# A change to a kernel

A Trainium2 kernel in raw Bass. Each change is traced through the code before it is run; then its result is given, and at the end why.

## The inputs

From the reference program:

~~~python
D_MODEL = 2048
BATCH = 1
SEQ = 256
DEPTH = 2
DEC_BATCH = 1
DEC_SEQ = 32
PAST_LEN = 256
CHUNK = 64
N_MIXERS = 2
N_LRU_LAYERS = (DEPTH + 1) // 2
N_POOL_LAYERS = DEPTH // 2
D_RNN = D_MODEL
LRU_HEADS = 8
LRU_BLOCK = D_RNN // LRU_HEADS
CONV_WIDTH = 4
LRU_C = 8.0
POOL_WINDOWS = (2, 4, 8, 16)
POOL_GROUPS = 4
POOL_GROUP_DIM = D_MODEL // POOL_GROUPS
POOL_STATE = max(POOL_WINDOWS) - 1
MOE_GROUPS = 4
MOE_EXPERTS_PER_GROUP = 4
N_EXPERTS = MOE_GROUPS * MOE_EXPERTS_PER_GROUP
MOE_TOP_K = 2
D_EXPERT = 512
DEEPNORM_ALPHA = (2.0 * DEPTH) ** 0.25
DEEPNORM_BETA = (8.0 * DEPTH) ** -0.25
LN_EPS = 1e-5
kernel_name = "hawk_pool_hmoe_stream_step"
F32 = jnp.float32
~~~

The reference program's inputs, by name, type and shape:

~~~text
x_prompt: float32 [1, 256, 2048]
x_sample: float32 [1, 32, 2048]
state_lru_h: float32 [1, 1, 2048]
state_lru_conv: float32 [1, 1, 3, 2048]
state_pool: float32 [1, 1, 15, 2048]
lru_w_in: float32 [1, 2048, 4096]
lru_conv_w: float32 [1, 4, 2048]
lru_conv_b: float32 [1, 2048]
lru_w_a: float32 [1, 8, 256, 256]
lru_b_a: float32 [1, 8, 256]
lru_w_x: float32 [1, 8, 256, 256]
lru_b_x: float32 [1, 8, 256]
lru_lambda: float32 [1, 2048]
lru_w_out: float32 [1, 2048, 2048]
pool_w: float32 [1, 4, 512, 512]
pool_scale: float32 [1, 2048]
ln_g: float32 [2, 2, 2048]
ln_b: float32 [2, 2, 2048]
moe_router_g_w: float32 [2, 2048, 4]
moe_router_g_b: float32 [2, 4]
moe_router_e_w: float32 [2, 2048, 16]
moe_router_e_b: float32 [2, 16]
moe_w_gate_up: float32 [2, 16, 2048, 1024]
moe_w_down: float32 [2, 16, 512, 2048]
~~~

## The kernel

This version passes the check below. Parts that the changes do not touch are left out, as marked.

~~~python
import numpy as np
import concourse.bass as bass
from concourse import mybir
from contextlib import ExitStack
F32 = mybir.dt.float32
F32R = mybir.dt.float32r
I32 = mybir.dt.int32
ALU = mybir.AluOpType
ACT = mybir.ActivationFunctionType
AX = mybir.AxisListType
D = 2048
KD = D // 128
TP, TS = 256, 32
T = TP + TS
TILES = [(0, 128), (128, 128), (256, 32)]
# ... lines 16 to 20 left out
NG, NE = 4, 4
# ... lines 22 to 24 left out
ES = 64
# ... lines 26 to 33 left out
NSLOT, SLOT = 6, 4096
# ... lines 35 to 63 left out
ROW_BANK = (0, 1, 2, 3, 7, 5)
# ... lines 65 to 75 left out
TGP = TG + 1
# ... lines 77 to 90 left out
        self.eng, self.sem, self.n, self.i, self.per = eng, sem, 0, None, 0
# ... lines 92 to 102 left out
def encoder_step(nc, A, O):
    ctx = ExitStack()
    with ctx:
        def sb(name, shape, dt=F32):
            return ctx.enter_context(nc.sbuf_tensor(name, shape, dt))
        def sem(name):
            return ctx.enter_context(nc.semaphore(name))
        with nc.sbuf_tensor("ring_lo", [128, NSLOT, SLOT], F32R) as ring_lo:
            pass
        ring = sb("ring", [128, NSLOT, SLOT])
        xT = sb("xT", [128, KD, T])
        z = xT
        with nc.sbuf_tensor("ylo", [128, KD, T], F32R) as ylo:
            pass
        with nc.sbuf_tensor("gate_hi", [128, 3 * D], F32R) as gate_hi:
            pass
        xtok = sb("xtok", [128, 3, D])
        with nc.sbuf_tensor("uc_split", [128, 12 * TGP], F32R) as uc_split:
# ... lines 121 to 127 left out
        ident = sb("ident", [128, 128])
# ... lines 129 to 132 left out
        before = sb("before", [128, 128])
# ... lines 134 to 155 left out
        tstat = sb("tstat", [128, 3, 3])
        tvar, trstd, tnmr = [tstat[:, i, :] for i in range(3)]
# ... lines 158 to 177 left out
        src_now = sb("src_now", [128, 1], I32)
        dst_now = sb("dst_now", [128, 2], I32)
        gslot = sb("gslot", [128, NE])
        zstat = mean[:, 0:24].rearrange("p (a b) -> p a b", a=4)
        zmv = sb("zmv", [128, 2])
# ... lines 183 to 188 stand in the diff
            n = int(np.prod(shape))
            v = tensor[:, at:at + n]
            names = " ".join("abc"[:len(shape)])
            kw = {"abc"[i]: s for i, s in enumerate(shape[1:], 1)}
            return v.rearrange(f"p ({names}) -> p {names}", **kw) if len(shape) > 1 else v
# ... lines 194 to 200 stand in the diff
        xsel = carve(xsel_f, 0, KD, NE * ES)
        up = carve(work, 0, FE)
        act = carve(work, FE, 2, KF * W)
        sel = carve(work, 1280, NE, ES)
        spread_to = carve(work, 1536, NE, W)
        slot_iota = carve(work, 1920, WINS * W)
        slot_gate = carve(work, 2688, WINS * NE)
        slot_rank = carve(work, 2720, (WINS + 1) * NE)
        slot_tok = carve(work, 2756, WINS, 2)
        slot_f = carve(work, 2772, 2, WINS)
        members = carve(work, 2788, 3, NG + NG * NE)
# ... lines 212 to 217 stand in the diff
        pair = carve(arena, 3044, 3, 16)
        th = carve(arena, 0, FE)
        P = carve(arena, FE, 3, WINS * W)
        XS, ZS = xtok[0:W, 0, :], xtok[0:W, 1, :]
        prow = carve(sqm, 0, 3, 128)
        xTf = xT[:, :, :].rearrange("p k t -> p (k t)")
        ln_row = [xTf[0:W, i * D:(i + 1) * D] for i in range(2)]
        res_row = [ln_row, [arena[0:W, FE:FE + D], xtok[0:W, 2, :]]]
# ... lines 226 to 229 left out
        UC, GG, GS, TR, TX, AA = [carve(arena, i * 2 * TGP, 2, TGP)[:, :, 0:TG] for i in range(6)]
        UC_all = carve(arena, 0, 2, TGP)
        UC_lo, UC_hi = [carve(uc_split, i * 2 * TGP, 2, TGP) for i in (3, 5)]
        gates_hi = gate_hi[:, KD * T:KD * T + 1024]
        TL = carve(sqm, 0, 2, TG)
        sq_last = [sqm[:, 0:T], sqm[:, T:2 * T], uext[:, 0, 0:T], uext[:, 1, 0:T]]
        sq_of = {0: [arena[:, i * T:(i + 1) * T] for i in range(KD - 4)] + sq_last, 2: sq_last * (KD // 4)}
        xtf = xtok[:, :, :].rearrange("p i d -> p (i d)")
        yT = carve(xtf, 0, KD, T)
        spare = xtf[:, D:3 * D]
        PX = PW + TP + PW + TS
        pext, pa, pb = [carve(xsel_f, i * 4 * PX, 4, PX) for i in range(3)]
        pdiff = [carve(work, 0, 4, T), carve(arena, D, 4, T)]
# ... lines 243 to 253 left out
        vself = sem("vself")
        tr_full = {i: sem(f"tr_full{i}") for i in (0, 1, 2)}
        tr_act = {i: sem(f"tr_act{i}") for i in (0, 1, 2)}
# ... lines 257 to 268 left out
        z_ready = {i: sem(f"z_ready{i}") for i in (0, 2)}
# ... lines 270 to 278 left out
        two = range(2)
# ... lines 280 to 286 left out
        route_ready = [sem(f"route_ready{i}") for i in two]
        th_ready = [sem(f"th_ready{i}") for i in two]
        gated = [sem(f"gated{i}") for i in two]
        sel_ready = [sem(f"sel_ready{i}") for i in two]
        act_ready = [sem(f"act_ready{i}") for i in two]
        last_ready = [sem(f"last_ready{i}") for i in two]
        vmoe = [sem(f"vmoe{i}") for i in two]
        x_out = [sem(f"x_out{i}") for i in two]
# ... lines 295 to 298 left out
        src_ready = [sem(f"src_ready{i}") for i in two]
        dst_ready = [sem(f"dst_ready{i}") for i in two]
        rows_in = [sem(f"rows_in{i}") for i in two]
        rows_turned = [sem(f"rows_turned{i}") for i in two]
        xsel_even = [sem(f"xsel_even{i}") for i in two]
        xsel_odd = [sem(f"xsel_odd{i}") for i in two]
        act_turned = [sem(f"act_turned{i}") for i in two]
        kept = [sem(f"kept{i}") for i in two]
# ... lines 307 to 321 stand in the diff
        pool_diff = sem("pool_diff")
        out_st = sem("out_st")
        w_in = A["lru_w_in"][0].rearrange("(k p) e -> p k e", p=128)
        w_a = A["lru_w_a"].rearrange("l h i j -> (l h i j)")
        w_x = A["lru_w_x"].rearrange("l h i j -> (l h i j)")
        w_out = A["lru_w_out"][0].rearrange("(k p) e -> p k e", p=128)
        pool_w = A["pool_w"][0].rearrange("g (k p) j -> g p k j", p=128)
        x_rows = [nc.dram_tensor(f"x_rows{l}", (T, D), F32).ap() for l in two]
        n_rows = nc.dram_tensor("n_rows", (T, D), F32).ap()
        gu_w = [A["moe_w_gate_up"][l].rearrange("e d f -> (e d f)") for l in two]
        dn_w = [A["moe_w_down"][l].rearrange("e f d -> (e f d)") for l in two]
# ... lines 333 to 341 left out
        def _(eng):
            xp, xs = A["x_prompt"][0], A["x_sample"][0]
            for i, (t0, m) in enumerate(TILES):
                src = xp[t0:t0 + m, :] if t0 < TP else xs
                eng.dma_start(xtok[0:m, i, :], src).then_inc(x_in[i], 16)
            def rows(v, src):
                r0, q = (v % 8) * KD, v // 8
                eng.dma_start(prow[r0:r0 + src.shape[0], q, :], src).then_inc(prm_in, 16)
# ... lines 350 to 355 left out
            def router_offsets():
                for l in two:
                    eng.dma_start(brow[0:4, l:l + 1], A["moe_router_g_b"][l].rearrange("(j o) -> j o", o=1)).then_inc(brow_in, 16)
                    eng.dma_start(brow[4:20, l:l + 1], A["moe_router_e_b"][l].rearrange("(j o) -> j o", o=1)).then_inc(brow_in, 16)
            def affine_and_zero_rows():
                for l in two:
# ... lines 362 to 364 left out
                for t0, m in TILES:
                    eng.dma_start(n_rows[t0:t0 + m, :].rearrange("t (a c) -> t a c", c=256),
                                  place[0:m, 0:256].unsqueeze(1).to_broadcast([m, D // 256, 256])).then_inc(back_in, 16)
# ... lines 368 to 372 left out
            for h in range(HEADS):
                for j in range(3):
# ... lines 375 to 390 left out
                    else:
                        for a, w in enumerate((w_a, w_x)):
                            src = w[h * (256 * 256):(h + 1) * (256 * 256)].rearrange("(k p j) -> p k j", k=2, p=128)
# ... lines 394 to 409 left out
            def window_loads(l, group, seq, base, first=False):
# ... lines 411 to 413 left out
                for kind, e in WINDOW_ORDER:
                    for c in range(CHUNKS_OF[kind]):
                        w, per_expert = (gu_w[l], D * 2 * FE) if kind == "gu" else (dn_w[l], FE * D)
                        at = snap(group * (NE * per_expert) + (e * per_expert + c * 128 * SLOT))
                        src = w[bass.ds(at, 128 * SLOT)].rearrange("(p f) -> p f", p=128)
                        if first and p == NSLOT:
                            eng.wait_ge(rows_in[l], 16)
                            eng.dma_start(spare, src).then_inc(spare_in, 16)
# ... lines 422 to 432 left out
                        eng.dma_start(ring_at(n), src).then_inc(ring_ready[slot_of(n)], 16)
                        p += 1
            extra = 0
            for l, base in enumerate((C_MOE0, C_MOE1)):
# ... lines 437 to 454 left out
                if l == 0:
# ... lines 456 to 460 left out
                    for c, landed in ((slice(0, D // 2), back_in), (slice(D // 2, D), back_late)):
                        for dst, (t0, m) in zip((xtok[:, 0, c], xtok[:, 2, c], xtok[W:128, 1, c]), TILES):
                            eng.dma_start(dst, n_rows[t0:t0 + m, c]).then_inc(landed, 16)
        @block.gpsimd
        def _(eng):
            eng.memset(ident[:, :], 0.0).then_inc(consts, 1)
# ... lines 467 to 470 left out
            eng.affine_select(out=ident[:, :], in_=ident[:, :], compare_op=ALU.not_equal, fill=1.0, base=0,
# ... lines 472 to 477 left out
            def moe(l):
                def fetch(turn):
                    eng.wait_ge(x_out[l], 48)
                    eng.wait_ge(src_ready[l], turn)
                    eng.indirect_dma_start(xtok[:, 0, :], None, x_rows[l], bass.IndirectOffsetOnAxis(src_now[:, 0:1], 0),
                                           bounds_check=T - 1, oob_is_err=False).then_inc(rows_in[l], 16)
                def put(turn=None):
                    if turn is None:
                        eng.wait_ge(rows_last[l], 1)
                    else:
                        eng.wait_ge(x_out[l], 48)
# ... lines 489 to 494 left out
                    else:
                        eng.indirect_dma_start(O["y_prompt"][0], bass.IndirectOffsetOnAxis(dst_now[0:W, 0:1], 0), ZS, None,
                                               bounds_check=TP - 1, oob_is_err=False).then_inc(rows_out[l], 16)
                        eng.indirect_dma_start(O["y_sample"][0], bass.IndirectOffsetOnAxis(dst_now[0:W, 1:2], 0), ZS, None,
                                               bounds_check=TS - 1, oob_is_err=False).then_inc(rows_out[l], 16)
                def window(turn, first=False):
                    if not first:
                        put(turn)
# ... lines 503 to 508 stand in the diff
                eng.wait_ge(route_ready[l], 1)
                n_win = eng.value_load(route_i[0:1, l, 0:1], min_val=NG, max_val=NG + MORE)
                with eng.Fori(FLAT + 2, n_win + 2) as turn:
                    window(turn)
                if l == 1:
# ... lines 514 to 525 left out
        def _(eng):
            for l in two:
# ... lines 528 to 534 left out
            def rows(v, src):
                r0, q = (v % 8) * KD, v // 8
                eng.dma_start(prow[r0:r0 + src.shape[0], q, :], src).then_inc(prm_in, 16)
# ... lines 538 to 542 left out
            def turn_in(n):
                q, t0 = n % 4, TILES[n // 4][0]
                eng.wait_ge(tr_full[0], n + 1)
                eng.activation(xT[:, 4 * q:4 * q + 4, t0:t0 + 128],
                               ps[:, IN_BANK[n], :].rearrange("p (k c) -> p k c", k=4), ACT.Copy).then_inc(tr_act[0], 1)
# ... lines 548 to 557 stand in the diff
            def high_part(p):
                n, at = ((p // PARTS_HEAD) * 3 + (p % PARTS_HEAD) // PARTS_CHUNK if p < PARTS_LRU else
                         C_OUT + (p - PARTS_LRU) // PARTS_CHUNK), p % PARTS_CHUNK
                if n == 0:
                    eng.wait_ge(first_in[at], 16)
                elif at == 0:
                    eng.wait_ge(ring_ready[slot_of(n)], ready_at(n))
                eng.wait_ge(parts_used, p + 1)
                eng.activation(whi[:, p % NPART, :], ring_at(n)[:, at * PART:(at + 1) * PART], ACT.Copy)\
                   .then_inc(hi_ready, 1)
            def high_of_x(q):
                eng.activation(yhi[:, 4 * q:4 * q + 4, 0:TP], xT[:, 4 * q:4 * q + 4, 0:TP], ACT.Copy).then_inc(xs_hi, 1)
            eng.wait_ge(tr_act[0], 3)
# ... lines 571 to 573 left out
            eng.activation(xT[:, :, TP:T], ps[:, TAIL_BANK, :].rearrange("p (k c) -> p k c", k=KD), ACT.Copy)\
               .then_inc(tr_act[0], 1)
            eng.wait_ge(tr_act[0], 4)
            eng.activation(yhi[:, :, TP:T], xT[:, :, TP:T], ACT.Copy).then_inc(xs_tail_hi, 1)
# ... lines 578 to 581 left out
            eng.wait_ge(tr_act[0], 5)
# ... lines 583 to 587 left out
            for a in range(2):
                eng.wait_ge(init_tr, 1 + a)
                eng.activation(wrT[:, :, a * 10:a * 10 + 10, :].rearrange("p l j k -> p j l k"),
                               ps[:, 2 + a, 0:320].rearrange("p (j l k) -> p j l k", j=10, l=2), ACT.Copy).then_inc(init_cp, 1)
            eng.wait_ge(init_tr, 3)
            eng.activation(poolpre[:, :, :].rearrange("p r k -> p (r k)"), ps[:, 7, 0:KD * PW], ACT.Copy)\
               .then_inc(init_cp, 1)
            eng.wait_ge(init_tr, 4)
            eng.activation(prmT[:, 0:336], ps[:, 5, 0:336], ACT.Copy).then_inc(init_cp, 1)
            eng.wait_ge(derived, 1)
            eng.activation(sp[1][:, :], sp[0][:, :], ACT.Exp, scale=-1.0).then_inc(lam_exp, 1)
            def gelu_tanh(h):
                eng.wait_ge(gin_ready, h + 1)
                eng.activation(GG[:, :, 0:T], GS[:, :, 0:T], ACT.Tanh, scale=0.7978845608028654)\
                   .then_inc(gtanh_ready, 1)
            for h in range(HEADS):
# ... lines 604 to 607 left out
                for b in range(2):
                    eng.activation(uext[:, b, CW - 1:CW - 1 + TP], ps[:, b, 0:TP], ACT.Copy)
                    eng.activation(uext[:, b, TP + 2 * (CW - 1):UX], ps[:, b, TP:T], ACT.Copy)\
                       .then_inc(u_copied, 1)
                for p in range(8, 12):
                    high_part(h * PARTS_HEAD + p)
                    if p == 8:
# ... lines 615 to 617 left out
                        eng.activation(gates_hi, ring_at(n)[:, 0:1024], ACT.Copy).then_inc(gates_hi_ready, 1)
                    if p == 9:
                        eng.wait_ge(uc_ready, h + 1)
                        eng.activation(UC_hi[:, :, :], UC_all[:, :, :], ACT.Copy).then_inc(uc_hi_ready, 1)
# ... lines 622 to 627 left out
                for b in range(2):
                    blk = h * 2 + b
                    eng.activation(TR[:, b, :], ps[:, 4 + b, 0:TG], ACT.Tanh, scale=0.5,
                                   bias=half_ba[:, bass.ds(blk, 1)])
                    last = eng.activation(TX[:, b, :], ps[:, 6 + b, 0:TG], ACT.Tanh, scale=0.5,
                                          bias=half_bx[:, bass.ds(blk, 1)])
                last.then_inc(ri_read, 1)
                eng.wait_ge(ri_read, h + 2)
                for b in range(2):
                    blk = h * 2 + b
                    c = c_lam[:, bass.ds(blk, 1)]
                    eng.activation(AA[:, b, :], TR[:, b, :], ACT.Exp, scale=c, bias=c)
                    last = eng.activation(TL[:, b, :], TR[:, b, :], ACT.Tanh, scale=c, bias=c)
# ... lines 641 to 644 left out
                eng.activation(TL[:, :, :], TL[:, :, :], ACT.Sqrt, scale=-1.0, bias=tiny[:, 0:1])\
                   .then_inc(mult_ready, 1)
            eng.wait_ge(head_done, HEADS + 1)
            eng.activation(yhi[:, 14:KD, :], yT[:, 14:KD, :], ACT.Copy).then_inc(yhi_ready, 1)
            def squares(n, blocks):
                for k in blocks:
                    eng.wait_ge(z_ready[n], k + 1)
# ... lines 652 to 659 left out
            def layer_norm(n):
                squares(n, range(12, KD))
                eng.wait_ge(stat_done[n], 1)
                eng.activation(msq[:, 0:T], ps[:, 6, 0:T], ACT.Copy).then_inc(sums_copied, 1)
                eng.wait_ge(var_ready[n], 1)
                eng.activation(trstd, tvar, ACT.Sqrt).then_inc(std_ready[n], 1)
            def moe(l):
                if l == 0:
                    eng.wait_ge(brow_in, 128)
# ... lines 669 to 677 stand in the diff
                eng.wait_ge(ex_in, 2 * l + 1)
                eng.activation(r4[1][:, :, :], r4[0][:, :, :], ACT.Exp).then_inc(ex_out, 1)
                eng.wait_ge(ex_in, 2 * l + 2)
                eng.activation(r1[3][:, :, :], r1[2][:, :, :], ACT.Exp).then_inc(ex_out, 1)
                if l == 0:
                    eng.wait_ge(cstT_full, 1)
                    eng.activation(cstT[:, :], ps[:, 6, 128:256], ACT.Copy).then_inc(cstT_ready, 1)
# ... lines 685 to 689 left out
                eng.wait_ge(x_out[l], 48)
                eng.wait_ge(rows_in[l], 16)
                if l == 0:
                    for dst, name in zip(res_row[0], ("ln_g", "ln_b")):
                        eng.dma_start(dst, A[name][0, 0:1, :].to_broadcast([W, D])).then_inc(ln_row_in, 16)
                if l == 1:
                    for i, name in enumerate(("ln_g", "ln_b")):
                        eng.dma_start(ln_row[i], A[name][1, 1:2, :].to_broadcast([W, D])).then_inc(ln_row_in, 16)
                base = C_MOE0 if l == 0 else C_MOE1
                def even_rows(w, q):
                    eng.wait_ge(rows_turned[l], w * PAIRS + (q + 1))
                    for b in range(2):
                        k = 2 * q + b
                        last = eng.activation(xsel[:, k, :], ps[:, 6, b * 256:(b + 1) * 256], ACT.Identity,
                                              scale=affine_of[:, l, 0, k:k + 1], bias=affine_of[:, l, 1, k:k + 1])
                    last.then_inc(xsel_even[l], 1)
                def take_last(used):
                    for r, c in enumerate(LAST_OF_BANK):
                        eng.wait_ge(parts_used, used - BANK_LEFT[r])
                        last = eng.activation(last_block[c * QB:(c + 1) * QB, :], ps[3 * QB:4 * QB, 2 + r, :], ACT.Copy)
# ... lines 710 to 713 left out
                def normalise(done, done_sem):
                    if l == 0:
                        eng.wait_ge(znorm_ready[l], done)
                        eng.activation(ZS, ZS, ACT.Identity, scale=zr[0:W, :], bias=zn[0:W, :]).then_inc(done_sem, 1)
                def window(w, first=False, own=False, ahead=False):
# ... lines 719 to 732 left out
                    eng.activation(spread_to[0:ES, :, :], ps[0:ES, 7, 0:NE * W].rearrange("p (e s) -> p e s", e=NE),
                                   ACT.Copy).then_inc(act_ready[l], 1)
                    for e in range(NE):
                        eng.wait_ge(parts_used, seq * PARTS_WIN + (parts0 + GU_END[e]))
                        eng.activation(th[0:ES, :], ps[0:ES, e % 2, :], ACT.Tanh, scale=0.5)
                        eng.activation(up[0:ES, :], ps[ES:2 * ES, e % 2, :], ACT.Copy).then_inc(th_ready[l], 1)
# ... lines 739 to 742 left out
                        eng.activation(act[:, e % 2, :], ps[:, 6 + e % 2, 0:KF * W], ACT.Copy).then_inc(act_ready[l], 1)
                        if e == 0 and first:
                            eng.wait_ge(places_done, l + 1)
                            eng.activation(places_raw, ps[:, 5, RAW_AT:RAW_AT + WINS * W // 4], ACT.Copy).then_inc(places_out, 1)
                        if e == 0 and first and l == 1:
                            eng.wait_ge(slots_full, 3 * l + 3)
                            eng.dma_start(res_row[1][0], A["ln_g"][1, 0:1, :].to_broadcast([W, D])).then_inc(ln_row_in, 16)
                            eng.wait_ge(parts_used, seq * PARTS_WIN + (parts0 + (NSLOT + 1) * PARTS_CHUNK))
                            eng.dma_start(res_row[1][1], A["ln_b"][1, 0:1, :].to_broadcast([W, D])).then_inc(ln_row_in, 16)
# ... lines 752 to 765 left out
                if l == 0:
                    act_extra.append(eng.snap(n_win - NG))
                    eng.wait_ge(znorm_ready[0], n_win)
                    for q in range(2):
                        c = slice(q * 512, (q + 1) * 512)
                        eng.activation(ZS[:, c], ZS[:, c], ACT.Identity, scale=zr[0:W, :], bias=zn[0:W, :])\
                           .then_inc(rows_last[0], 1)
                    for k in range(0, KD, 2):
                        eng.wait_ge(back_turned, k + 1)
                        g, b = (V_LNG + 1) * KD + k, (V_LNB + 1) * KD + k
                        eng.activation(xT[:, k, :], ps[:, BACK_BANK[k % 8], 0:T], ACT.Identity, scale=prmT[:, g:g + 1],
                                       bias=prmT[:, b:b + 1]).then_inc(x_ready[1], 1)
# ... lines 778 to 780 left out
            for q in range(4):
                eng.wait_ge(pst_full, q + 1)
                eng.activation(prow_out[:, q * 512:(q + 1) * 512], ps[0:PT, 4, :], ACT.Copy)\
# ... lines 784 to 788 left out
            eng.dma_start(O["pool_sample"][0, 0], prow_out[TS:PT, :]).then_inc(out_st, 16)
# ... lines 790 to 794 left out
        def _(eng):
            mm = nc.tensor.matmul
            eng.wait_ge(consts, 9)
            def turn_in(n):
                i, q = n // 4, n % 4
                for b in range(4):
                    k = 4 * q + b
                    last = nc.tensor.transpose(ps[:, IN_BANK[n], b * 128:(b + 1) * 128],
# ... lines 803 to 818 stand in the diff
                    nc.tensor.transpose(ps[:, 3, 0:128], ident[:, :], ident[:, :])
            stay_warm(14)
            eng.wait_ge(x_in[0], 16)
            for n in range(4):
                turn_in(n)
# ... lines 824 to 827 left out
            eng.wait_ge(tr_act[0], 1)
# ... lines 829 to 832 left out
            eng.wait_ge(tr_act[0], 2)
            for k in range(KD):
                last = nc.tensor.transpose(ps[:, TAIL_BANK, k * TS:(k + 1) * TS], xtok[0:TS, 2, k * 128:(k + 1) * 128],
                                           ident[0:TS, 0:TS])
            last.then_inc(tr_full[0], 1)
            eng.wait_ge(wr_in, 64)
            for a in range(2):
                for j in range(a * 10, a * 10 + 10):
                    src = wg_row[:, :, j] if j < 4 else we_row[:, :, j - 4]
                    last = nc.tensor.transpose(ps[:, 2 + a, (j % 10) * 32:(j % 10 + 1) * 32], src, ident[0:32, 0:32])
# ... lines 843 to 845 left out
            for a in range(2):
                last = nc.tensor.transpose(ps[:, 7, a * 120:(a + 1) * 120], pstrow[:, a, :], ident[0:120, 0:120])
# ... lines 848 to 850 left out
            for q in range(3):
                r = 128 if q < 2 else 80
                last = nc.tensor.transpose(ps[:, 5, q * 128:q * 128 + r], prow[0:r, q, :], ident[0:r, 0:r])
            last.then_inc(init_tr, 1)
            for h in range(HEADS):
                for j in range(2):
# ... lines 857 to 863 left out
                    for q in range(PARTS_CHUNK):
# ... lines 865 to 870 left out
                        for k in range(4 * q, 4 * q + 4):
                            for b in range(2):
# ... lines 873 to 875 left out
                                mm(o, hi, yhi[:, k, :], start=(k == 0), stop=False)
# ... lines 877 to 904 left out
            def sum_blocks(n, r):
# ... lines 906 to 913 left out
                elif n == 2:
# ... lines 915 to 917 left out
                for j in range(4):
                    at = (n // 2) * 20 * KD + 4 * r + j
                    last = mm(ps[32 * j:32 * (j + 1), 5, 0:T], wr_all[:, at:at + 31 * KD + 1:KD], z[:, 4 * r + j, :],
# ... lines 921 to 923 left out
            def total(n):
                eng.wait_ge(sums_copied, n + 2)
                for a, partial in enumerate((mean, msq)):
                    for i in range(3):
                        last = mm(ps[:, 7, 3 * a + i:3 * a + i + 1], partial[:, i * 128:(i + 1) * 128], ones[:, 0:1],
                                  start=True, stop=True)
                last.then_inc(stat_done[n], 1)
            for i in range(N_OUT):
                n = C_OUT + i
                if i >= 2:
                    eng.wait_ge(z_ready[0], 2 * (i - 1))
                if i == 1:
                    eng.wait_ge(router_ready, 1)
                    for l in two:
                        for a in range(2):
                            last = mm(ps[:, 5, 32 + (2 * l + a) * 20:32 + (2 * l + a + 1) * 20],
                                      scol[:, l, a:a + 1].to_broadcast([20, 128]), ident[0:20, 0:20], start=True, stop=True)
# ... lines 941 to 943 left out
                for q in range(PARTS_CHUNK):
# ... lines 945 to 948 left out
                    for k in range(4 * q, 4 * q + 4):
# ... lines 950 to 952 left out
                        for b in range(2):
# ... lines 954 to 956 left out
                            mm(o, hi, yhi[:, k, :], start=(k == 0), stop=False)
                            mm(o, hi, ylo[:, k, :], start=False, stop=False)
                            last = mm(o, lo, yhi[:, k, :], start=False, stop=(k == KD - 1))
                    last.then_inc(parts_used, 1)
            def stay_awake(n):
                for _ in range(n):
                    mm(ps[:, 2, 0:T], ones[:, :], prmT[:, 0:T], start=True, stop=True)
            def moe(l):
                eng.wait_ge(lgT_ready, l + 1)
                for i, (t0, m) in enumerate(TILES):
                    last = mm(ps[0:m, 6, i * 32:i * 32 + 20], lgT[:, t0:t0 + m], fold[:, :], start=True, stop=True)
# ... lines 968 to 973 stand in the diff
                mm(ps[:, 4, m:3 * m], ones[:, :], members[:, 0:2, :].rearrange("p i m -> p (i m)"), start=False, stop=False,
                   skip_group_check=True)
                mm(ps[:, 4, 2 * m:3 * m], ones[:, :], members[:, 0, :], start=False, stop=True, skip_group_check=True)\
                    .then_inc(cnt_done, 1)
                if l == 0:
                    eng.wait_ge(cst_done, 1)
                    nc.tensor.transpose(ps[:, 6, 128:256], cst[:, :, :].rearrange("p b j -> p (b j)"), ident[:, :])\
                        .then_inc(cstT_full, 1)
                base = C_MOE0 if l == 0 else C_MOE1
                def slots(at, m, c0):
                    for i in range(3):
                        last = mm(ps[0:W, 5, at:at + m], P[:, i, 0:W], vals[:, i, c0:c0 + m], start=(i == 0), stop=(i == 2))
                    last.then_inc(slots_full, 1)
                def places_of_all():
                    for i in range(3):
                        for c in range(4):
                            last = mm(ps[c * QB:(c + 1) * QB, 5, RAW_AT:RAW_AT + WINS * W // 4], vals[:, i, :],
# ... lines 991 to 993 left out
                def turn_places():
                    for h in range(WINS // 4):
                        last = nc.tensor.transpose(ps[0:W, 5, 64 + h * 128:64 + (h + 1) * 128],
                                                   places_raw[:, h * W:(h + 1) * W], ident[:, :])
                    last.then_inc(slots_full, 1)
                def select_rows(w, q):
# ... lines 1000 to 1002 left out
                    if q >= 2:
                        eng.wait_ge(xsel_odd[l] if q % 2 else xsel_even[l], w * (PAIRS // 2) + (q // 2))
                    for b in range(2):
                        k = 2 * q + b
                        last = mm(ps[:, 6 + q % 2, b * 256:(b + 1) * 256], XS.rearrange("s (c p j) -> s c j p", c=4, j=4)[:, k // 4, k % 4, :],
# ... lines 1008 to 1016 stand in the diff
                def window(w, first=False, own=False, ahead=False):
                    seq = w if l == 0 else w + pe_extra[0]
                    def turn_spread():
                        for e in range(NE):
                            last = nc.tensor.transpose(ps[0:ES, 7, e * W:(e + 1) * W], sel[0:W, e, :], ident[0:W, 0:W])
                        last.then_inc(act_turned[l], 1)
                    def turn_act(e):
                        eng.wait_ge(gated[l], w * NE + (e + 1))
                        eng.wait_ge(act_ready[l], w * (NE + 1) + 1)
                        for f in range(KF):
                            last = mm(ps[:, 6 + e % 2, f * W:(f + 1) * W], th[0:ES, :].rearrange("s (c p j) -> s c j p", c=2, j=2)[:, f // 2, f % 2, :],
                                      spread_to[0:ES, e, :], start=True, stop=True)
                        last.then_inc(act_turned[l], 1)
                    for i, (kind, e, q) in enumerate(WINDOW_PARTS):
# ... lines 1031 to 1036 left out
                        if first and i == OVER_AT:
                            eng.wait_ge(oh_ready, 2 * l + 2)
                            over = r4[4]
                            mm(ps[:, 4, 0:3 * NG], before[:, :], over[:, :, :].rearrange("p i g -> p (i g)"), start=True,
                               stop=False, skip_group_check=True)
                            mm(ps[:, 4, NG:3 * NG], ones[:, :], over[:, 0:2, :].rearrange("p i g -> p (i g)"), start=False,
                               stop=False, skip_group_check=True)
                            mm(ps[:, 4, 2 * NG:4 * NG], ones[:, :], over[:, 0:1, :].to_broadcast([128, 2, NG]), start=False,
                               stop=False, skip_group_check=True)
                            for j in (1, 2):
                                last = mm(ps[:, 4, 3 * NG:4 * NG], ones[:, :], over[:, j, :], start=False, stop=(j == 2),
# ... lines 1048 to 1144 left out
            for g in range(NG):
# ... lines 1146 to 1155 left out
                for b in range(4):
                    if g >= 1:
                        eng.wait_ge(z_ready[2], 4 * (g - 1) + b + 1)
# ... lines 1159 to 1168 left out
        def _(eng):
# ... lines 1170 to 1214 left out
            for n in (1, 3, 5, 7):
                q, t0 = n % 4, TILES[n // 4][0]
# ... lines 1217 to 1281 left out
            for h in range(HEADS):
# ... lines 1283 to 1346 left out
                STT(yT[:, bass.ds(h * 2, 2), 0:TP], GG[:, :, 0:TP], 0.5, TR[:, :, 0:TP], ALU.mult, ALU.mult)
                STT(yT[:, bass.ds(h * 2, 2), TP:T], GG[:, :, TP:T], 0.5, TR[:, :, TG - TS:TG], ALU.mult, ALU.mult)\
                    .then_inc(head_done, 1)
                lk.check()
            def out_add(i):
                eng.wait_ge(parts_used, NPART + PARTS_LRU + (i + 1) * PARTS_CHUNK)
                for b in range(2):
                    k = 2 * i + b
                    STT(z[:, k, :], xT[:, k, :], ALPHA, ps[:, k % 4, 0:T], ALU.mult, ALU.add).then_inc(z_ready[0], 1)
# ... lines 1356 to 1363 left out
            for part in range(NPART, PARTS_OUT):
# ... lines 1365 to 1367 left out
                if part == NPART + 1:
                    keep_state(HEADS - 1)
                    for l in two:
                        gain = prmT[:, (V_LNG + 2 * l) * KD:(V_LNG + 2 * l + 1) * KD]
                        ins = TT_(wrT[:, l, :, :], wrT[:, l, :, :], gain.unsqueeze(1).to_broadcast([128, 20, KD]), ALU.mult)
                    eng.wait_ge(router_sums, 2)
                    V.tensor_copy(srow[:, :, :, :], ps[:, 5, 32:112].rearrange("p (l a j) -> p l a j", l=2, a=2)).then_inc(router_ready, 1)
                    signal(cst_done, 1)
            for i in range((PARTS_OUT - 1 - NPART) // PARTS_CHUNK, N_OUT):
                out_add(i)
            eng.wait_ge(z_ready[0], KD)
# ... lines 1379 to 1384 stand in the diff
                eng.wait_ge(lgT_done, l + 1)
                eng.wait_ge(back_in, 48)
                V.tensor_copy(lgT[:, :], ps[:, 5, 0:T]).then_inc(lgT_ready, 1)
                eng.wait_ge(stat_done[n], 2)
                tmean, tmsq = ps[:, 7, 0:3], ps[:, 7, 3:6]
                link(V.tensor_copy(tnmr, tmean))
                link(TT_(tvar, tnmr, tnmr, ALU.mult))
# ... lines 1392 to 1394 left out
                link(V.reciprocal(trstd, trstd))
                STT(tnmr, tnmr, -1.0, trstd, ALU.mult, ALU.mult).then_inc(cols_ready, 1)
                eng.wait_ge(cols_ready, l + 1)
                for i in range(3):
                    ins = STT(shift_of[:, i, :], srow[:, l, 0, :], tnmr[:, i:i + 1], srow[:, l, 1, :], ALU.mult, ALU.add)
                link(ins)
                eng.wait_ge(lg_done, l + 1)
                for i, (t0, m) in enumerate(TILES):
                    ins = STT(logit[0:m, i, :], ps[0:m, 6, i * 32:i * 32 + 20], trstd[0:m, i:i + 1], shift_of[0:m, i, :],
                              ALU.mult, ALU.add)
                link(ins)
            def bc(v, n):
                return v.to_broadcast([128, 3, n])
            def first_max(out, v, m):
                link(V.tensor_reduce(m, v, AX.X, ALU.max))
                link(TT_(out, v, m.unsqueeze(2).to_broadcast([128, 15, 4]), ALU.is_equal))
                link(TT_(out, out, firstw[:, :].unsqueeze(1).to_broadcast([128, 15, 4]), ALU.mult))
                link(V.tensor_reduce(first_at, out, AX.X, ALU.max))
                link(TT_(out, out, first_at.unsqueeze(2).to_broadcast([128, 15, 4]), ALU.is_equal))
            def moe(l):
# ... lines 1415 to 1419 left out
                TT_(r4[0][:, :, :], lg, tops[:, :, 0:1].to_broadcast([128, 3, 4]), ALU.subtract).then_inc(ex_in, 1)
# ... lines 1421 to 1424 left out
                for i in range(3):
                    ins = TT_(members[:, i, NG:].rearrange("p (g j) -> p g j", g=4),
                              Gh[:, i, :].unsqueeze(2).to_broadcast([128, 4, 4]), masked[:, 5 * i + 1:5 * i + 5, :], ALU.mult)
# ... lines 1428 to 1431 left out
                link(TT_(gw[:, :, :], Gh, gidx[:, :].unsqueeze(1).to_broadcast([128, 3, 4]), ALU.mult))
# ... lines 1433 to 1547 left out
                def choose(lk, ranks):
                    lk(TS_(rslot[0:W, :], ranks, -1.0, None, ALU.add))
                    TT_(sel[0:W, :, :], iota_f[0:W, 0:ES].unsqueeze(1).to_broadcast([W, NE, ES]),
                        rslot[0:W, :].unsqueeze(2).to_broadcast([W, NE, ES]), ALU.is_equal).then_inc(sel_ready[l], 1)
# ... lines 1552 to 1565 left out
                def row_scale(done):
# ... lines 1567 to 1569 left out
                    if l == 0:
                        STT(zn[0:W, :], zmv[0:W, 0:1], -1.0, zr[0:W, :], ALU.mult, ALU.mult).then_inc(znorm_ready[l], 1)
                def row_affine(h):
                    c = slice(h * 1024, (h + 1) * 1024)
                    STT(ZS[:, c], ZS[:, c], zmv[0:W, 0:1], ln_row[0][:, c], ALU.subtract, ALU.mult).then_inc(vaff[l], 1)
                def row_finish(done, h, done_sem):
                    c = slice(h * 1024, (h + 1) * 1024)
                    eng.wait_ge(vaff[l], done * 2 + (h + 1))
# ... lines 1578 to 1587 left out
                def window(w, first=False, own=False, ahead=False):
# ... lines 1589 to 1623 left out
                    for e in range(NE):
                        eng.wait_ge(th_ready[l], w * NE + (e + 1))
                        lk(STT(th[0:ES, :], th[0:ES, :], 1.0, ps[0:ES, e % 2, :], ALU.add, ALU.mult))
                        TT_(th[0:ES, :], th[0:ES, :], up[0:ES, :], ALU.mult).then_inc(gated[l], 1)
# ... lines 1628 to 1696 left out
                else:
                    eng.wait_ge(znorm_ready[0], n_win)
# ... lines 1699 to 1702 left out
            def pool_add(g):
# ... lines 1704 to 1706 left out
                for b in range(4):
                    k = 4 * g + b
                    c = V_SCALE * KD + k
                    STT(z[:, k, :], ps[:, b, 0:T], prmT[:, c:c + 1], z[:, k, :], ALU.mult, ALU.add)\
                        .then_inc(z_ready[2], 1)
# ... lines 1712 to 1715 left out
            def pool_prepare(g):
# ... lines 1717 to 1722 left out
                src = pext
                for j in range(g + 1):
# ... lines 1725 to 1728 left out
                    src = dst
                if g >= 2:
                    eng.wait_ge(z_ready[2], 4 * (g - 1))
# ... lines 1732 to 1739 left out
            for k in range(1, KD, 2):
                eng.wait_ge(back_turned, k + 1)
                g, b = (V_LNG + 1) * KD + k, (V_LNB + 1) * KD + k
                TS_(xT[:, k, :], ps[:, BACK_BANK[k % 8], 0:T], prmT[:, g:g + 1], prmT[:, b:b + 1], ALU.mult, ALU.add).then_inc(x_odd, 1)
# ... lines 1744 to 1771 left out
~~~

## The check

Each version is built for the chip and then run in the instruction-level simulator with its race detector on. The run must end, and the outputs must be finite and agree with the reference within bounds. A version can fail by a data race, a semaphore race, a deadlock, NaN or inf, wrong values, a read of memory that it has not written, or a refusal by the build. The simulator fills memory that was never written with NaN and refuses most reads of bytes that still belong to an earlier tile.

## Change 1, to the kernel above

~~~diff
--- before.py
+++ after.py
@@ -183,6 +183,7 @@
         zr = sb("zr", [128, 1])
         zn = sb("zn", [128, 1])
         route_f = sb("route_f", [128, 8])
+        sample_stat = sb("sample_stat", [128, 2])
         route_i = sb("route_i", [1, 2, 8], I32)
         ps = ctx.enter_context(nc.psum_tensor("ps", [128, 8, 512], F32))
         def carve(tensor, at, *shape):
@@ -194,7 +195,7 @@
         with nc.sbuf_tensor("work", [128, NPART * PART], F32) as work:
             pass
         whi = sb("whi", [128, NPART, PART], F32R)
-        with nc.sbuf_tensor("xsel", [128, KD * NE * ES], F32) as xsel_f:
+        with nc.sbuf_tensor("xsel", [128, KD * T], F32) as xsel_f:
             pass
         operands = sb("operands", [128, KD * T], F32R)
         yhi = carve(operands, 0, KD, T)
@@ -212,6 +213,8 @@
         rslot = carve(work, 2848, NE)
         places_raw = carve(work, 2852, WINS * W // 4)
         last_block = carve(work, 3584, 512)
+        four_of = carve(work, 3044, TS, 4)
+        sample = carve(xsel_f, KD * NE * ES, 4, TS, 4)
         Gh = members[:, :, 0:NG]
         best, second, masked = [carve(arena, 2816 + i * 60, 15, 4) for i in range(3)]
         top, runner, first_at = [carve(arena, 2996 + i * 15, 15) for i in range(3)]
@@ -307,15 +310,16 @@
         z_done = [sem(f"z_done{i}") for i in two]
         zvar_ready = [sem(f"zvar_ready{i}") for i in two]
         zstd_ready = [sem(f"zstd_ready{i}") for i in two]
-        znorm_ready = [sem(f"znorm_ready{i}") for i in two]
+        znorm_ready = {0: sem("znorm_ready0")}
         rows_ready = [sem(f"rows_ready{i}") for i in two]
         rows_last = [sem(f"rows_last{i}") for i in two]
         rows_out = [sem(f"rows_out{i}") for i in two]
         vrow = [sem(f"vrow{i}") for i in two]
         vscale = [sem(f"vscale{i}") for i in two]
-        vaff = [sem(f"vaff{i}") for i in two]
+        vaff = {1: sem("vaff1")}
         vgate = [sem(f"vgate{i}") for i in two]
         ln_row_in = sem("ln_row_in")
+        sample_ready, four_done, four_copied = sem("sample_ready"), sem("four_done"), sem("four_copied")
         back_in, back_late, back_turned, x_odd = sem("back_in"), sem("back_late"), sem("back_turned"), sem("x_odd")
         cst_done, cstT_full, cstT_ready = sem("cst_done"), sem("cstT_full"), sem("cstT_ready")
         pst_full, pst_copied = sem("pst_full"), sem("pst_copied")
@@ -503,6 +507,8 @@
                     eng.wait_ge(x_out[l], 48)
                     eng.wait_ge(kept[l], turn)
                     fetch(turn)
+                eng.wait_ge(z_ready[2 * l], KD)
+                eng.tensor_copy(sample, xT[:, :, TP:T].rearrange("p (c q) t -> p q t c", c=4)).then_inc(sample_ready, 1)
                 fetch(1)
                 for w in range(FLAT):
                     window(w + 2, w == 0)
@@ -548,10 +554,10 @@
             def evacuate_rows(which, part):
                 for n in part:
                     i, q = n // 4, n % 4
-                    m = TILES[i][1]
                     eng.wait_ge(tr_full[which], n + 1)
-                    eng.activation(xtok[0:m, i, q * 512:(q + 1) * 512], ps[0:m, ROW_BANK[n % 6], :], ACT.Identity,
-                                   scale=trstd[0:m, i:i + 1], bias=tnmr[0:m, i:i + 1]).then_inc(tr_act[which], 1)
+                    scale, bias = (trstd[:, i:i + 1], tnmr[:, i:i + 1]) if i < 2 else (sample_stat[:, 0:1], sample_stat[:, 1:2])
+                    eng.activation(xtok[:, i, q * 512:(q + 1) * 512], ps[:, ROW_BANK[n % 6], :], ACT.Identity,
+                                   scale=scale, bias=bias).then_inc(tr_act[which], 1)
             turn_in(0)
             turn_in(2)
             turn_in(4)
@@ -669,9 +675,19 @@
                 eng.wait_ge(cols_ready, l + 1)
                 def rows(i):
                     t0, m = TILES[i]
-                    evacuate_rows(1 + l, range(4 * i, 4 * i + 4))
-                    eng.wait_ge(tr_act[1 + l], 4 * i + 4)
-                    eng.dma_start(x_rows[l][t0:t0 + m, :], xtok[0:m, i, :]).then_inc(x_out[l], 16)
+                    last = min(4 * i + 4, 9)
+                    if i == 1:
+                        eng.wait_ge(four_done, l + 1)
+                        eng.activation(sample_stat[:, :], ps[:, 4, 256:258], ACT.Copy).then_inc(four_copied, 1)
+                    elif i == 2:
+                        eng.wait_ge(four_copied, l + 1)
+                    evacuate_rows(1 + l, range(4 * i, last))
+                    eng.wait_ge(tr_act[1 + l], last)
+                    if i < 2:
+                        eng.dma_start(x_rows[l][t0:t0 + m, :], xtok[:, i, :]).then_inc(x_out[l], 16)
+                    else:
+                        eng.dma_start(x_rows[l][t0:t0 + m, :].rearrange("t (c d) -> (t c) d", c=4), xtok[:, i, 0:512])\
+                            .then_inc(x_out[l], 16)
                 rows(0)
                 rows(1)
                 rows(2)
@@ -803,16 +819,20 @@
                                                xtok[:, i, k * 128:(k + 1) * 128], ident[:, :])
                 last.then_inc(tr_full[0], 1)
             def rows_of_x(which):
-                for n in range(12):
+                for n in range(9):
                     i, q = n // 4, n % 4
-                    t0, m = TILES[i]
                     if n == 4:
                         eng.wait_ge(cols_ready, which)
+                        mm(ps[:, 4, 256:258], four_of[0:TS, :, :].rearrange("s t c -> s (t c)"), tstat[0:TS, 1:3, 2],
+                           start=True, stop=True).then_inc(four_done, 1)
                     elif n >= 6:
                         eng.wait_ge(tr_act[which], n - 5)
+                    if n == 8:
+                        eng.wait_ge(sample_ready, which)
                     for b in range(4):
-                        last = nc.tensor.transpose(ps[0:m, ROW_BANK[n % 6], b * 128:(b + 1) * 128],
-                                                   xT[:, 4 * q + b, t0:t0 + m], ident[:, :])
+                        src = (xT[:, 4 * q + b, i * 128:(i + 1) * 128] if i < 2 else
+                               sample[:, b, :, :].rearrange("p t c -> p (t c)"))
+                        last = nc.tensor.transpose(ps[:, ROW_BANK[n % 6], b * 128:(b + 1) * 128], src, ident[:, :])
                     last.then_inc(tr_full[which], 1)
             def stay_warm(n):
                 for _ in range(n):
@@ -968,6 +988,7 @@
                 last.then_inc(lg_done, 1)
                 rows_of_x(1 + l)
                 eng.wait_ge(oh_ready, 2 * l + 1)
+                eng.wait_ge(four_copied, l + 1)
                 m = NG + NG * NE
                 mm(ps[:, 4, 0:3 * m], before[:, :], members[:, :, :].rearrange("p i m -> p (i m)"), start=True, stop=False,
                    skip_group_check=True)
@@ -1008,9 +1029,9 @@
                                   sel[0:W, :, :].rearrange("p e j -> p (e j)"), start=True, stop=True)
                     last.then_inc(rows_turned[l], 1)
                 eng.wait_ge(P_ready, 2 * l + 1)
-                eng.wait_ge(tr_act[1 + l], 12)
+                eng.wait_ge(tr_act[1 + l], 6)
                 slots(0, 2 + NE, 0)
-                eng.wait_ge(tr_act[1 + l], 12)
+                eng.wait_ge(tr_act[1 + l], 9)
                 if l == 0:
                     eng.wait_ge(cstT_ready, 1)
                 stay_awake(8)
@@ -1379,6 +1400,7 @@
             eng.wait_ge(parts_used, NPART + PARTS_LRU + PARTS_OUT)
             def layer_norm(n):
                 l = n // 2
+                V.tensor_copy(four_of[0:TS, :, :], ident[0:TS, 0:TS].unsqueeze(2).to_broadcast([TS, TS, 4]))
                 eng.wait_ge(stat_done[n], 1)
                 V.tensor_copy(mean[:, 0:T], ps[:, 7, 0:T]).then_inc(sums_copied, 1)
                 link(V.memset(logit[:, :, :], 0.0))
~~~

### Trace

1. The hunks in order:
   - `sample_stat` [128,2] is added.
   - `xsel_f` grows to KD*T.
   - New views: `four_of` (work, 3044) and `sample` (xsel_f, 4096).
   - `znorm_ready` and `vaff` become one-entry dicts; three semaphores are added.
   - GpSimd copies the sample columns of `xT` into `sample`.
   - `evacuate_rows` uses all 128 partitions, with `sample_stat` for i = 2.
   - ACT's `rows(i)` ends at 4, 8, 9, copies bank 4 columns 256:258, and stores tile 2 as 128 rows of 512.
   - PE's `rows_of_x` runs 9 turns with a small matmul at n == 4.
   - PE waits on `four_copied` before the counts.
   - Two `tr_act` waits change from 12 to 6 and 9.
   - VectorE writes `four_of`.

2. Space. `xsel_f` was 16*4*64 = 4096 words and is now 16*288 = 4608. `operands` opens at the same point with 4608, so the overlay adds nothing. `sample` covers 4096 + 4*32*4 = 4608, exactly to the end. `sample_stat` adds 8 bytes per partition; the total cannot be formed. Semaphores go up by one net; the full list is left out.

3. Does `four_of` hit another view in `work`? `slot_gate` minus `slot_iota` is 768 = WINS*W, and `slot_rank` minus `slot_gate` is 32 = WINS*4, so WINS = 8 and W = 96. `places_raw` takes 2852 + 192 = 3044. `four_of` takes 3044 to 3172. `last_block` starts at 3584. `pdiff[0]` ends at 1152. `pair` at 3044 is in `arena`. No printed view overlaps it; lines 226 to 229 are left out.

4. `four_of` overlays `whi`, which PE reads in the output projection. The VectorE write comes after `eng.wait_ge(parts_used, NPART + PARTS_LRU + PARTS_OUT)`. Each high part was written by ACT before PE used it, so both older accesses are over. In layer 1 the earlier reader is layer 0's small matmul, whose `four_done` led to ACT's copy and `four_copied`, on which PE waited before the counts that VectorE later used. That orders the rewrite.

5. Is `four_of` ready for PE? VectorE writes it, then the linked statistics chain follows and `STT(tnmr...)` increments `cols_ready`. PE waits `cols_ready >= which` (1, then 2). The linked instructions lie between, so the copy is complete. The same wait covers `trstd` and `tnmr` in `tstat`.

6. The matmul value. Stationary [32,128] has column 4t+c equal to 1 in row t. Moving `tstat[0:TS, 1:3, 2]` is [32,2]: trstd and tnmr of tile 2. Output row p is the pair of token p//4. K = 32 on both operands, start partition 0 on both, fp32, output in PSUM: legal. The partitions above 31, where tile 2 has no tokens, are not used.

7. Bank 4. The Trainium skill's PSUM page states that two engines on one bank and quadrant at once is an error and that a first matmul clears the whole bank's bits. The small group is a single start/stop matmul. ACT reads it after `four_done`; the counts, with start=True in the same bank, come after `eng.wait_ge(four_copied, l + 1)`. VectorE's printed `layer_norm` reads banks 5, 6 and 7. Earlier LRU gate reads of bank 4 by ACT precede the `yhi` work that fed the projection. The pool-state copies also use bank 4. If they precede layer norm 2 on ACT, `msq` and `sums_copied` come behind them in ACT's queue and lead to `stat_done` and `cols_ready`. If they follow moe(1), they are later altogether. The placement is not fully printed.

8. Sample values. `"p (c q) t -> p q t c"`, c=4, gives `sample[b,t,c]` = block 4c+b. PE's transpose b writes row 4t+c, columns b*128 on, which is x[t, 512c + 128b + j]. The store is `"t (c d) -> (t c) d"` with d = 512: row 4t+c is x[t, 512c:512c+512]. These agree, and the merge is contiguous since 4*512 = 2048. The 128 by 512 shapes match.

9. Is `sample` written too early? It covers yhi[14,64:] and yhi[15]. GpSimd waits `z_ready[2*l]` for KD = 16. For l = 0 the sixteenth increment follows VectorE's wait on the last projection part, so PE's `yhi` reads are over. For l = 1, `pool_add` gives 4*4 = 16 increments; `pext`, `pa` and `pb` use 3*4*318 = 3816 words, and `xsel` uses 4096. Neither touches `sample`. PE waits `sample_ready >= which`: 1, 2.

10. Can `xT` change under GpSimd's read? The first of the later writers are the `ln_row` DMAs into `xTf`, after `x_out[l] >= 48`. The third `x_out` needs tr_act 9, hence tr_full 9, hence `sample_ready`. The read is finished. GpSimd touches only SBUF, with three free dimensions of fp32.

11. Turns by hand. n = 0..5 use banks 0,1,2,3,7,5. n = 6 waits tr_act 1, n = 7 waits 2, n = 8 waits 3 and reuses bank 2, evacuated at count 3. ACT evacuates 0..3, waits 4; 4..7, waits 8; 8, waits 9. Both sides total 9.

12. The lowered waits. `slots` writes bank 5; its last row use is n = 5, evacuated at count 6, so 6 suffices. `stay_awake` writes bank 2; n = 8 is evacuated at count 9. Bank 7 (n = 4) and banks 0 and 1 (n = 6, 7) are covered by 9. Another waiter for 12 would hang; none is printed, though several blocks are left out.

13. Deadlock question. ACT's `rows(1)` waits `four_done`; PE issues that matmul at n == 4 after `cols_ready`, which VectorE gives, and needs nothing from ACT beyond the statistics. GpSimd waits on VectorE increments already due. For l = 1 it first finishes moe(0), whose final rows ACT marks before the pool layer. No cycle.

14. `sample_stat` is written by ACT and read by ACT as scale and bias. `elif i == 2: eng.wait_ge(four_copied, l + 1)` gives the needed semaphore on the same engine.

15. `xtok[32:128, 2, 0:512]` is newly written. In layer 0 it overlays `ylo`, finished with the projection. In layer 1 it held returned rows, transposed before `back_turned`, on which both ACT and VectorE waited. The `spare` load waits `rows_in`, behind `x_out` 48, so it cannot overwrite the store's source.

16. The dicts. Printed uses of `znorm_ready` are `[0]` or under `if l == 0`. `vaff[l]` in `row_affine` and `row_finish` would raise a KeyError if reached with l = 0; the calls are left out. The layer-0 path normalises through `zr` and `zn`, which fits their being layer-1 only.

17. Weighing: no printed line yields a fault. The riskiest new access is GpSimd's write of `sample` over the tail of `yhi`, closed by `eng.wait_ge(z_ready[2 * l], KD)`. The residual risk lies in unseen callers of `vaff`, the semaphore count, and the pool-state use of bank 4. The forecast is a pass.

Verdict before the run: it passes the check (chance of passing: 82 in 100).

### Result

The version passed the check.

## Why change 1 passed

A near version failed with a data race:

~~~text
PsumBankConflict: PSUM bank conflict (core 0): PE WRITE(ps) and the earlier DVE READ(ps) both use PSUM bank 6, partitions 0-31, and nothing orders them: the earlier instruction is DVE instruction #433 and engine PE is only synchronized with DVE instructions through #427.
[cut]
~~~

From that version to this one:

~~~diff
--- before.py
+++ after.py
@@ -677,7 +677,8 @@
                     t0, m = TILES[i]
                     last = min(4 * i + 4, 9)
-                    if i == 2:
+                    if i == 1:
                         eng.wait_ge(four_done, l + 1)
-                        eng.activation(sample_stat[:, :], ps[:, 6, 256:258], ACT.Copy).then_inc(four_copied, 1)
+                        eng.activation(sample_stat[:, :], ps[:, 4, 256:258], ACT.Copy).then_inc(four_copied, 1)
+                    elif i == 2:
                         eng.wait_ge(four_copied, l + 1)
                     evacuate_rows(1 + l, range(4 * i, last))
@@ -823,9 +824,9 @@
                     if n == 4:
                         eng.wait_ge(cols_ready, which)
+                        mm(ps[:, 4, 256:258], four_of[0:TS, :, :].rearrange("s t c -> s (t c)"), tstat[0:TS, 1:3, 2],
+                           start=True, stop=True).then_inc(four_done, 1)
                     elif n >= 6:
                         eng.wait_ge(tr_act[which], n - 5)
                     if n == 8:
-                        mm(ps[:, 6, 256:258], four_of[0:TS, :, :].rearrange("s t c -> s (t c)"), tstat[0:TS, 1:3, 2],
-                           start=True, stop=True).then_inc(four_done, 1)
                         eng.wait_ge(sample_ready, which)
                     for b in range(4):
@@ -988,4 +989,5 @@
                 rows_of_x(1 + l)
                 eng.wait_ge(oh_ready, 2 * l + 1)
+                eng.wait_ge(four_copied, l + 1)
                 m = NG + NG * NE
                 mm(ps[:, 4, 0:3 * m], before[:, :], members[:, :, :].rearrange("p i m -> p (i m)"), start=True, stop=False,
~~~

The easiest place to break is the PSUM bank of the small matmul that spreads the sample statistics. It runs inside `rows_of_x`, while VectorE is still turning logits out of bank 6 with `ps[0:m, 6, i * 32:i * 32 + 20]`. PE's last VectorE wait there is `eng.wait_ge(cols_ready, which)`, and VectorE reads the logits only after that increment.

The near version wrote `ps[:, 6, 256:258]` at n == 8, and its message names that pair of engines and bank. Counting from the `cols_ready` instruction as #427, three `shift_of` and three logit instructions reach #433. The third logit read covers 32 rows, which matches partitions 0-31. The match is likely, since the ids are not tied to lines.

Different columns do not help: the PSUM page of the Trainium skill counts any two engines on one bank and quadrant as a collision. The passing version writes bank 4 at n == 4, where no printed VectorE read is open. ACT's read of bank 4 is then closed by `eng.wait_ge(four_copied, l + 1)` before the counts start there. Removing only that wait is not run.

On a chip. No chip run of this version is shown, and a pass in the simulator leaves that open.

The trace in hindsight. The forecast was right. Step 7 decided it: it names banks 5, 6 and 7 as VectorE's and finds the `four_copied` wait before the counts in bank 4. It does not say that a bank 6 choice would have collided with the logit reads after `cols_ready`. Steps 3, 7, 12, 15 and 16 rested partly on left-out lines. The result settles, for the simulator, that no waiter for 12 hangs, that no call reaches `vaff[0]`, that the semaphores fit, and that the pool-state use of bank 4 is ordered.

To carry over. When a small matmul is slipped into an existing sequence, list which engine still reads or writes its PSUM bank, whatever the columns, and find the wait on that engine's last access before it and on the new reader's access after it.
